# A change to a kernel

A Trainium2 kernel in Tile. Each change is traced through the code before it is run; then its result is given, and at the end why.

## The inputs

From the reference program:

~~~python
D_MODEL = 1024
BATCH = 1
SEQ = 512
DEPTH = 2
GRID_W = 64
CTX_LEN = 256
GDN_HEADS = 4
GDN_DK = 128
GDN_DV = 128
GDN_QK = GDN_HEADS * GDN_DK
GDN_V = GDN_HEADS * GDN_DV
GDN_CHUNK = 64
GDN_SHORT_CONV = 5
POOL_WINDOWS = (2, 4, 8, 16)
N_POOL = len(POOL_WINDOWS)
POOL_DIM = D_MODEL // 2
POOL_GROUP = POOL_DIM // N_POOL
E_K = GDN_QK
E_V = 2 * GDN_QK
E_GATE = E_V + GDN_V
E_POOL = E_GATE + GDN_V
E_SCAL = E_POOL + POOL_DIM
EVEN_IN = E_SCAL + 4 * GDN_HEADS
EVEN_MIX = GDN_V + POOL_DIM
SC_DIM = D_MODEL // 2
SC_WIDTH = 3
CF_DIM = D_MODEL // 2
CF_WIDTH = 31
ODD_IN = 3 * SC_DIM + 2 * CF_DIM
ODD_MIX = SC_DIM + CF_DIM
D_FF = ((8 * D_MODEL // 3 + 127) // 128) * 128
FFN_CONV = 3
ALPHA = (2 * DEPTH) ** 0.25
BETA = (8 * DEPTH) ** -0.25
LN_EPS = 1e-5
RMS_EPS = 1e-6
kernel_name = 'hybrid_gdn_pool_conv_diffusion_block'
_first_inputs = setup_inputs
_narrow_inputs = setup_inputs
~~~

The reference program's inputs, by name, type and shape:

~~~text
x: float32 [1, 512, 1024]
c: float32 [1, 1024]
ctx: float32 [1, 256, 1024]
c_ctx: float32 [1024]
ada_w: float32 [2, 1024, 6144]
ada_b: float32 [2, 6144]
ln_g: float32 [2, 2, 1024]
ln_b: float32 [2, 2, 1024]
even_w_in: float32 [1024, 2576]
even_w_out: float32 [1024, 1024]
gdn_conv_w: float32 [5, 1536]
gdn_a_log: float32 [2, 4]
gdn_dt_bias: float32 [2, 4]
gdn_norm_w: float32 [128]
pool_w: float32 [4, 128, 128]
pool_scale: float32 [512]
odd_w_in: float32 [1024, 2560]
odd_w_out: float32 [1024, 1024]
sconv_w: float32 [3, 512]
conf_conv_w: float32 [31, 512]
conf_ln_g: float32 [512]
conf_ln_b: float32 [512]
ffn_w_up: float32 [2, 1024, 5632]
ffn_conv_w: float32 [2, 3, 3, 2816]
ffn_w_down: float32 [2, 2816, 1024]
~~~

## The kernel

This version passes the check below. Parts that the changes do not touch are left out, as marked.

~~~python
import math
from contextlib import ExitStack
import concourse.bass as bass
import concourse.tile as tile
from concourse import mybir
from concourse._compat import with_exitstack
F32 = mybir.dt.float32
F32R = mybir.dt.float32r
AF = mybir.ActivationFunctionType
ALU = mybir.AluOpType
AX = mybir.AxisListType
P = 128
T = 512
C = 256
D = 1024
KD = D // P
H = 4
DFF = 2816
KF = DFF // P
NCH = 6
NCC = 2
ALPHA = 4.0 ** 0.25
LN_EPS = 1e-5
RMS_EPS = 1e-6
GW = 64
GR = T // GW
HALVES = ((0, 256), (256, 512))
WHOLE = ((0, 512),)
POOL_WINDOWS = (2, 4, 8, 16)
MUL, ADD, SUB = ALU.mult, ALU.add, ALU.subtract
PARAM_SHAPES = (
# ... lines 32 to 36 left out
EVEN_SHAPES = (("tri", (4, P)), ("par", (3, P)), ("lvl", (2, P)), ("blk", (P,)), ("rev", (P,)), ("poolw", (4, P)),
               ("id16", (16,)), ("up16", (16,)), ("low16", (16,)))
PLAN = 'b0 k0 k1 e0 q0 n0 e1 q1 v0 g0 i0 n1 v1 g1 x0 p0 p1 r1 p2 g2 w2 p3 w0 g3 w3 d0 w1 d1 a20'
NI = 3
NX = 4
SHARE = 0.4
SHARE_OUT = (0.5, 0.5)
SHARE_ODD = 0.1
SHARE_ADA = 0
SHARE_DOWN = 0.5
LAST = (4, 4)
LAST_FFN = 2
ADE = 1
LATE2 = 3
READY = (2, 2)
FIRST = (3, 3, 3)
AHEAD = 3
ADA_FFN = 4
ADA0 = 2
ADA_RATE = 2
AHEAD_ODD = 4
BANKS = (4, 4)
EVEN_RINGS = ("0", "1")
RINGS = ("001", "1")
RINGS_ODD = ("01", "1")
RINGS_ADA = ("01", "1")
# ... lines 63 to 65 left out
SHARE_EVEN = 0.1
# ... lines 67 to 69 left out
ADN = 3
REST_DVE = 0
LN_POOL = ()
LN_POOL_OUT = (3,)
LN_DVE = ()
OUT_ORDER = (0, 3, 1, 5, 6, 2, 7, 4)
FAR = 6
ODD = 'c0 c1 s0 c2 s1 c3 s2 s3'
PK, RAWS, SPLITS = 4, 4, 4
WK = [0, 1]
XB = 3
KT = 1
BUFS = dict(p0=4, p1=4, late=4, tmp=5, kc=4, vc=2, vt=5, el=4, ec=2, mg=8, inv=10, z=3, at=2, n1=2, vn=2, kd=4, s0=2, s1=2,
            oo=8, osq=1, ada=4)
def offsets(shapes):
    d, o = {}, 0
    for name, shape in shapes:
        d[name] = (o, shape)
        o += math.prod(shape)
    return d
PARAMS, EVENS = offsets(PARAM_SHAPES), offsets(EVEN_SHAPES)
def together(chains, n, each=None):
    active = []
    while chains or active:
        while chains and len(active) < n:
            active.append(chains.pop(0))
        for x in list(active):
            if next(x, 0) == 0:
                active.remove(x)
        if each:
            each()
class Kernel:
    def __init__(self, ctx, tc, a, out, dbg=None, stop=None):
        self.ctx, self.tc, self.nc, self.a, self.out = ctx, tc, tc.nc, a, out
        self.dbg = dbg or (lambda *x: None)
        self.stop = stop
        self.nl = 0
    def pool(self, name, bufs=1, psum=False, ctx=None):
        kw = {"space": bass.MemoryType.PSUM} if psum else {}
        return (ctx or self.ctx).enter_context(self.tc.tile_pool(name=name, bufs=bufs, **kw))
    def constants(self):
        nc, a = self.nc, self.a
        cp = self.cp = self.pool("const")
        self.cvec = cp.tile([P, KD, 2], F32, name="cvec")
        nc.sync.dma_start(out=self.cvec, in_=a["cvec"])
        prm = cp.tile([P, a["prm"].shape[1]], F32, name="prm")
# ... lines 116 to 124 left out
        self.ones = cp.tile([P, P], F32, name="ones")
        nc.vector.memset(self.ones, 1.0)
        self.onesn = cp.tile([P, 2], F32, name="onesn")
        nc.vector.memset(self.onesn, 1.0 / D)
        self.eps = cp.tile([P, 2], F32, name="eps")
        nc.vector.memset(self.eps[:, 0:1], LN_EPS)
        nc.vector.memset(self.eps[:, 1:2], RMS_EPS)
        self.mod = cp.tile([P, 2, 80], F32, name="mod")
        self.ada_next = 0
        self.crow_ps = None
        self.crow = cp.tile([P, D], F32, name="crow")
    def raw(self, src):
        n = src.shape[-1]
        raw = self.wp.tile([P, PK * P], F32, tag="raw", bufs=RAWS, name="w_raw")
        self.nc.sync.dma_start(out=raw[:, :n], in_=src)
        return raw[:, :n]
    def piece(self, raw, ring=None, pin=False):
        nc = self.nc
        n = raw.shape[-1]
        tile_ = ring or (lambda nm: self.wp.tile([P, PK * P], F32R, tag=nm, bufs=SPLITS, name=nm))
# ... lines 145 to 148 left out
        self.nl += self.share
        eng = nc.vector if self.nl >= 1 else nc.gpsimd
        self.nl %= 1
        r = eng.tensor_tensor(out=lo[:, :n], in0=raw, in1=hi[:, :n].bitcast(F32), op=SUB)
# ... lines 153 to 155 left out
    def raws(self, src):
        n = src.shape[-1]
        return [self.raw(src[:, k:min(n, k + PK * P)]) for k in range(0, n, PK * P)]
    def weights(self, src, ring=None):
        return [w for raw in self.raws(src) for w in self.piece(raw, ring)]
# ... lines 161 to 172 left out
        def take():
            if ps:
                return ps.pop(0)
            p = self.mm("prod_ps")
            self.gemm(p, self.weights(srcs.pop(0)), self.uh, self.ul, 0, T)
            return p
        return take
    def gemm(self, o, ws, xh, xl, c0, c1, tick=None, ks=None, pin=False, clear=True):
        nc = self.nc
        n = len(xh) if ks else len(ws)
        for k in ks or range(n):
            if tick and k % PK == 0:
                tick()
            wh, wl = ws[k]
            for i, (w, x) in enumerate(((wh, xh), (wh, xl), (wl, xh))):
                r = nc.tensor.matmul(out=o, lhsT=w, rhs=x[k][:, c0:c1], start=clear and k == i == 0,
                                     stop=k == n - 1 and i == 2, skip_group_check=pin)
                if pin:
                    self.tc.keep_in_program_order(r)
    def bank(self, rings, name):
        self.turn[rings] = t = self.turn.get(rings, -1) + 1
        r = rings[t % len(rings)]
        return self.ps.tile([P, T], F32, tag=f"bank{r}", bufs=BANKS[int(r)], name=name)
    def mm(self, name="mm"):
        return self.bank(self.rings[0], name)
    def gd(self, name="gd"):
        return self.bank(self.rings[1], name)
    def start(self, km):
        nc, a = self.nc, self.a
        with ExitStack() as ctx:
            return self.start_in(km, self.pool("start", ctx=ctx))
    def start_in(self, km, sp):
        nc, a = self.nc, self.a
        htags = [t for t in ("n1", "at", "s0", "s1", "kd", "vn", "oo") for _ in range(self.bufs[t])]
        half = lambda i, dt, nm: self.ep.tile([P, C], dt, tag=htags[i], bufs=self.bufs[htags[i]], name=nm)
        aw, xi, ci, wk = [], [], [], {}
        for g in range(4):
            for k in range(0, KD, 2):
                w = sp.tile([P, 2, T], F32, tag="aw", bufs=12, name="ada_w")
                nc.sync.dma_start(out=w, in_=a["ada0"][g, :, k:k + 2])
                aw += [w[:, 0], w[:, 1]]
            x = sp.tile([P, 2, T], F32, tag="x", bufs=XB, name="x_in")
            nc.sync.dma_start(out=x, in_=a["xT"][:, 2 * g:2 * g + 2])
            xi += [[x[:, i, c0:c1] for c0, c1 in HALVES] for i in range(2)]
            c = sp.tile([P, 2, C], F32, tag="c", bufs=XB, name="c_in")
# ... lines 218 to 225 left out
        cs = self.cp.tile([P, KD, 2], F32, name="cs")
        nc.scalar.activation(out=cs, in_=self.cvec, func=AF.Silu)
        raw, wsc = (self.ep.tile([P, C], dt, tag="z", bufs=self.bufs["z"], name=f"scal_{nm}") for nm, dt in
# ... lines 229 to 232 left out
        m0 = self.cp.tile([P, 16, 2], F32, name="m0")
# ... lines 234 to 237 left out
        def keys(k):
            for m in range(2):
                self.gemm(pre[m][0], ws[m], self.ah, self.al, 0, T, ks=(k,), pin=True)
                self.gemm(pre[m][1], ws[m], self.ch, self.cl, 0, C, ks=(k,), pin=True, clear=m == 0)
        def ada(g, ps, ks):
            for k in ks:
                q = 32 * (k % 4)
                r = nc.tensor.matmul(out=ps[q:q + 2, :], lhsT=cs[:, k, :], rhs=aw[8 * g + k],
                                     start=k < 4, stop=k >= 4, skip_group_check=True)
                self.tc.keep_in_program_order(r)
        def clear():
            ps = self.mm("ada_ps")
            nc.vector.memset(ps, 0.0)
            return ps
        ps = clear()
        for g in range(4):
            ada(g, ps, range(KD))
            rows = sp.tile([P, T], F32, tag="rows", bufs=2, name="ada_rows")
# ... lines 256 to 289 left out
    def scalars(self, ps, w, g):
        for k in (2 * g, 2 * g + 1):
            for o, xh, xl in zip(ps, (self.ah, self.ch), (self.al, self.cl)):
                for i, x in enumerate((xh, xl)):
                    r = self.nc.tensor.matmul(out=o, lhsT=w[:, k, 0:32], rhs=x[k], start=k == i == 0,
                                              stop=k == KD - 1 and i == 1)
                    self.tc.keep_in_program_order(r)
# ... lines 297 to 312 left out
    def mods(self, i0, n, name):
        t = self.cp.tile([P, n], F32, name=name)
        self.nc.vector.tensor_tensor(out=t, in0=self.mod[:, 0, i0:i0 + n], in1=self.mod[:, 1, i0:i0 + n], op=ADD)
        self.nc.vector.tensor_tensor(out=t, in0=t, in1=self.mbias[:, i0:i0 + n], op=ADD)
        return t
    def modulation(self, j, sh, sc, tag):
        nc = self.nc
        cols = self.cp.tile([P, 4, KD], F32, name=f"cols_{tag}")
        g, b = self.lng[:, j], self.lnb[:, j]
        nc.vector.scalar_tensor_tensor(out=cols[:, 0], in0=sc, scalar=1.0, in1=g, op0=ADD, op1=MUL)
        nc.vector.scalar_tensor_tensor(out=cols[:, 1], in0=sc, scalar=1.0, in1=b, op0=ADD, op1=MUL)
        nc.vector.tensor_tensor(out=cols[:, 1], in0=cols[:, 1], in1=sh, op=ADD)
        nc.vector.tensor_scalar(out=cols[:, 2], in0=g, scalar1=ALPHA, scalar2=None, op0=MUL)
        nc.vector.tensor_scalar(out=cols[:, 3], in0=b, scalar1=ALPHA, scalar2=None, op0=MUL)
        return cols
    def ln_partial(self, z, st, c0, c1, first, eng=None):
        nc = self.nc
        if not st:
            st["s1"] = self.tp.tile([P, T], F32, tag="s1", bufs=1, name="ln_s1")
            st["s2"] = self.tp.tile([P, T], F32, tag="s2", bufs=1, name="ln_s2")
        s1, s2 = st["s1"][:, c0:c1], st["s2"][:, c0:c1]
        if first:
            nc.gpsimd.tensor_copy(out=s1, in_=z[:, c0:c1])
            nc.scalar.activation(out=s2, in_=z[:, c0:c1], func=AF.Square)
            return
        eng = eng or nc.gpsimd
        eng.tensor_tensor(out=s1, in0=s1, in1=z[:, c0:c1], op=ADD)
        sq = self.tp.tile([P, T], F32, tag="sq", bufs=2, name="ln_sq")[:, c0:c1]
        nc.scalar.activation(out=sq, in_=z[:, c0:c1], func=AF.Square)
        eng.tensor_tensor(out=s2, in0=s2, in1=sq, op=ADD)
    def ln_stats(self, st, rest, c0, c1, ones, res):
# ... lines 344 to 347 left out
        def sums(x, y, last):
            for e, t in enumerate((x, y)):
                for i in range(n):
                    nc.tensor.matmul(out=pe[:, 2 * (n * e + i):2 * (n * e + i) + 2], lhsT=t[:, i * P:(i + 1) * P],
                                     rhs=ones, start=e == 0 and i == 0 and not last, stop=last,
                                     skip_group_check=True)
        def wide(x):
            d = self.tp.tile([P, 4, P], F32, tag="lnd", bufs=2, name="ln_d")
            nc.vector.tensor_tensor(out=d[:, 0:n], in0=self.ident[:, None, :].broadcast_to([P, n, P]),
                                    in1=x.broadcast_to([P, n, P]), op=MUL)
            o = self.gd("ln_w")[:, 0:w]
            nc.tensor.matmul(out=o, lhsT=self.ones, rhs=d[:, 0:n].rearrange("p a b -> p (a b)"), start=True, stop=True)
            res.append(o)
# ... lines 361 to 365 left out
        sq = self.tp.tile([P, T], F32, tag="sq", bufs=2, name="ln_sq")[:, :w]
# ... lines 367 to 371 left out
        q = self.tp.tile([P, 4, 4], F32, tag="lnq", bufs=2, name="ln_q")[:, :, 0:n]
# ... lines 373 to 383 left out
    def split(self, x, h, l, eng=None):
        nc = self.nc
        nc.scalar.copy(out=h, in_=x)
        (eng or nc.gpsimd).tensor_tensor(out=l, in0=x, in1=h.bitcast(F32), op=SUB)
    def ln_apply(self, zs, st, rest, half, cols, uh, ul):
        nc = self.nc
        c0, c1 = half
        res = []
        far = () if c0 == 0 else LN_POOL if uh is not None else LN_POOL_OUT
        yield from self.ln_stats(st, rest, c0, c1, self.onesn, res)
        for i, (x, op) in enumerate(zip(list(res), (SUB, MUL))):
            y = x
            if far:
                y = self.tp.tile([P, C], F32, tag="lnw", bufs=2, name="ln_sb")
                nc.scalar.copy(out=y, in_=x)
            for n, k in enumerate(OUT_ORDER if uh is None else range(KD)):
                z = zs[k][:, c0:c1]
                if k in far:
                    nc.gpsimd.tensor_tensor(out=z, in0=z, in1=y, op=op)
                else:
                    nc.vector.tensor_tensor(out=z, in0=z, in1=x, op=op)
                if i == 0:
                    continue
                if uh is None:
# ... lines 408 to 410 left out
                    else:
                        nc.scalar.activation(out=z, in_=z, func=AF.Identity, scale=g, bias=b)
                    nc.sync.dma_start(out=self.out[k, :, c0:c1], in_=z)
                else:
                    u = self.tp.tile([P, C], F32, tag="u", bufs=3, name="ln_u")
                    nc.scalar.activation(out=u, in_=z, func=AF.Identity, scale=self.cols[cols][:, 0, k:k + 1],
                                         bias=self.cols[cols][:, 1, k:k + 1])
                    self.split(u, uh[k][:, c0:c1], ul[k][:, c0:c1], nc.vector if k % 2 == 0 else None)
# ... lines 419 to 422 left out
    def residual(self, cols):
        for k in range(KD):
            self.nc.scalar.activation(out=self.zs[k], in_=self.zs[k], func=AF.Identity, scale=cols[:, 2, k:k + 1],
                                      bias=cols[:, 3, k:k + 1])
            yield 1
# ... lines 428 to 435 left out
        def load(m):
            return self.weights(src[m])
        def tile_(m, ws, c0, c1, tick=None, ps=None):
            if ps is None:
                ps = self.mm("out_ps")[:, c0:c1]
                self.gemm(ps, ws, xh, xl, c0, c1, tick=tick)
            nc.vector.scalar_tensor_tensor(out=zs[m][:, c0:c1], in0=ps, scalar=gt[:, m:m + 1], in1=zs[m][:, c0:c1],
                                           op0=MUL, op1=ADD)
# ... lines 444 to 479 left out
    def ffn(self, layer, gt, cols):
        nc = self.nc
        with ExitStack() as ctx:
            fp = self.pool(f"ffn{layer}", ctx=ctx)
            ring = lambda nm: fp.tile([P, T], F32R, tag="h", bufs=2 * (KF - KD), name=nm)
            temp = lambda i, nm: fp.tile([P, T], F32, tag=("acc", "hid")[i], bufs=2, name=nm)
            self.ada_tile = lambda k: fp.tile([P, T], F32, tag="ada", bufs=ADA_FFN, name="ada_w")
# ... lines 487 to 496 left out
            for m in range(KF):
# ... lines 498 to 502 left out
                acc = temp(0, "f_acc")
                nc.scalar.activation(out=acc, in_=pa, func=AF.Copy, scale=w[:, 4:5])
                av = acc.rearrange("p (r c) -> p r c", c=GW)
                sv = pa.rearrange("p (r c) -> p r c", c=GW)
                for dr in (-1, 0, 1):
                    for dc in (-1, 0, 1):
                        if dr == 0 and dc == 0:
                            continue
                        tap = 3 * (dr + 1) + dc + 1
                        r0, r1 = max(0, -dr), GR - max(0, dr)
                        q0, q1 = max(0, -dc), GW - max(0, dc)
                        o = av[:, r0:r1, q0:q1]
                        nc.vector.scalar_tensor_tensor(out=o, in0=sv[:, r0 + dr:r1 + dr, q0 + dc:q1 + dc],
                                                       scalar=w[:, tap:tap + 1], in1=o, op0=MUL, op1=ADD)
                nc.scalar.activation(out=acc, in_=acc, func=AF.Silu)
                hid = temp(1, "f_hid")
# ... lines 519 to 525 left out
            def between(m):
                if layer == 0 and self.ada_next < 80:
                    self.ada_rest(min(ADN, 80 - self.ada_next), True)
                    if self.ada_next == 80:
                        self.columns(2)
# ... lines 531 to 534 left out
    def even(self):
        nc, a = self.nc, self.a
        with ExitStack() as ctx:
            self.rings = EVEN_RINGS
            cp = self.pool("ctx", ctx=ctx)
            km = cp.tile([P, a["even_k"].shape[1]], F32, name="even_k")
# ... lines 541 to 544 left out
            self.ada_tile = lambda k: self.ep.tile([P, T], F32, tag="ada", bufs=self.bufs["ada"], name="ada_w")
            first, scal = self.start(km)
            self.ep2 = self.pool("even2", ctx=ctx)
            self.dp = ctx.enter_context(self.tc.tile_pool(name="scratch", bufs=1, space=bass.MemoryType.DRAM))
# ... lines 549 to 551 left out
            def each(i):
                def f():
                    if left[0][i] and self.ada_next < 24:
                        left[0][i] -= 1
                        self.ada_rest(1, True)
                return f
# ... lines 558 to 582 left out
    def big(self, name, tag="tmp"):
        return self.ep2.tile([P, T + 16], F32, tag=tag, bufs=self.bufs[tag], name=name)
    def t1(self, tag, name=None):
        return self.ep.tile([P, 2, P], F32, tag=tag, bufs=self.bufs[tag], name=name or tag)
    def t2(self, tag, name=None):
        return self.ep2.tile([P, 4, P], F32, tag=tag, bufs=self.bufs[tag], name=name or tag)
    def gates(self, scal):
        nc, ep = self.nc, self.ep
        sm = lambda nm: ep.tile([P, NCH, 8], F32, name=f"sc_{nm}")
# ... lines 592 to 605 left out
        nc.scalar.activation(out=t, in_=y, func=AF.Abs)
        nc.scalar.activation(out=t, in_=t, func=AF.Exp, scale=-1.0)
        nc.vector.tensor_scalar(out=z, in0=t, scalar1=2.0, scalar2=None, op0=ADD)
        nc.vector.reciprocal(out=z, in_=z)
# ... lines 610 to 616 left out
        ea = ep.tile([P, 8], F32, name="sc_ea")
# ... lines 618 to 624 left out
        nc.scalar.activation(out=e1, in_=e1, func=AF.Exp)
        nc.scalar.activation(out=e2, in_=e2, func=AF.Exp, scale=-1.0)
        nc.vector.tensor_scalar(out=e2, in0=e2, scalar1=1.0, scalar2=None, op0=ADD)
        nc.vector.reciprocal(out=e2, in_=e2)
# ... lines 629 to 635 left out
        ex = ep.tile([P, 144], F32, name="gc_ex")
# ... lines 637 to 641 left out
        self.od = ep.tile([P, 3], F32, name="odd_blocks")
        nc.vector.tensor_scalar(out=self.od, in0=self.ev, scalar1=-1.0, scalar2=1.0, op0=MUL, op1=ADD)
        self.dbg("beta", self.beta)
    def running(self):
        nc, ep = self.nc, self.ep
        big = lambda nm: self.big(nm)[0:8, 0:T]
        def reverse():
            ps = self.gd("rev_ps")
            nc.tensor.matmul(out=ps[:, 0:24], lhsT=self.rev, rhs=self.g[:, :, 4:8], start=True, stop=True)
            nc.vector.tensor_copy(out=self.g[:, :, 4:8], in_=ps[:, 0:24].rearrange("p (c h) -> p c h", h=4))
        reverse()
        one = big("run_one")
        nc.gpsimd.memset(one, 1.0)
        nc.gpsimd.memset(one.rearrange("p (b i) -> p b i", i=16)[:, :, 0:1], 0.0)
        pb = self.gd("run_out")
        for c0, c1 in ((0, NCC), (NCC, NCH)):
# ... lines 658 to 665 left out
            pr = ep.tile([8, 8, 4], F32, tag="run_pre", bufs=2, name="run_pre")[:, 0:n // 64]
# ... lines 667 to 678 left out
    def qkv(self, m, lat, con, pre=None):
# ... lines 680 to 682 left out
        for x, h, l, n in ((con, self.ch, self.cl, C), (lat, self.ah, self.al, T)):
# ... lines 684 to 687 left out
            else:
                ps = self.mm("qkv_ps")
                self.gemm(ps[:, 0:n], ws, h, l, 0, n)
            nc.scalar.activation(out=x, in_=ps[:, :n], func=AF.Copy, scale=w[:, 2:3])
            for tap in (0, 1, 3, 4):
                s = tap - 2
                o = x[:, max(0, -s):n - max(0, s)]
                nc.vector.scalar_tensor_tensor(out=o, in0=ps[:, max(0, s):n - max(0, -s)], scalar=w[:, tap:tap + 1],
                                               in1=o, op0=MUL, op1=ADD)
            nc.scalar.activation(out=x, in_=x, func=AF.Silu)
    def hb(self, ap, n=P):
        return ap.broadcast_to([*ap.shape, n])
    def mask(self, m, n=4):
        return m[:, None, :].broadcast_to([P, n, P])
    def gd4(self, name):
        return self.gd(name).rearrange("p (q n) -> p q n", q=4)
    def chunk(self, x, c, h):
        lat, con = x
        return con[h][:, c * P:(c + 1) * P] if c < NCC else lat[h][:, (c - NCC) * P:(c - NCC + 1) * P]
    def tokens(self, x, j, name):
        ps = self.gd4(name)
        for q in range(4):
            self.nc.tensor.transpose(out=ps[:, q], in_=self.chunk(x, 2 * j + q // 2, q % 2), identity=self.ident)
        return ps
    def lat(self, name, tag="tmp"):
        return [self.big(name, tag)[:, 0:T] for _ in range(2)]
    def con(self, tag):
        return [self.ep.tile([P, C], F32, tag=tag, bufs=self.bufs[tag], name=tag) for _ in range(2)]
    def small(self, name, shape, bufs=2):
        return self.ep.tile([P, *shape], F32, tag=name, bufs=bufs, name=name)
    def keys(self, p, pre):
        s = {}
        kx = s["k"] = (self.lat("kl", f"p{p}"), self.con("kc"))
        for i in range(2):
            self.qkv(4 + 2 * p + i, kx[0][i], kx[1][i], pre and pre[i])
        return s
    def decay(self, p):
# ... lines 725 to 727 left out
        for j in range(3):
            pd = self.gd4("dd_ps")
            for c in (2 * j, 2 * j + 1):
                o = pd[:, 2 * (c % 2):2 * (c % 2) + 2]
                for d in range(2):
                    r = self.t1("inv", "r")
                    nc.gpsimd.tensor_tensor(out=r, in0=self.mask(self.tri[:, d], 2),
                                            in1=self.hb(self.g[:, c, 4 * d + h0:4 * d + h0 + 2]), op=MUL)
                    nc.tensor.matmul(out=o, lhsT=self.tri[:, 2 + d], rhs=r, start=d == 0, stop=d == 1)
# ... lines 737 to 740 left out
    def systems(self, p, s):
# ... lines 742 to 746 left out
        for j in range(3):
# ... lines 748 to 754 left out
            for c in range(2):
                t = self.t1("inv", "cb_t")
                nc.gpsimd.tensor_tensor(out=t, in0=m[:, 2 * c:2 * c + 2], in1=self.mask(self.blk, 2), op=MUL)
                nc.vector.tensor_reduce(out=cb[:, 4 * j + 2 * c:4 * j + 2 * c + 2],
                                        in_=t.rearrange("p q (b c) -> p q c b", c=16), axis=AX.X, op=ADD)
# ... lines 760 to 785 left out
    def base_inverse(self, p, cb):
        nc = self.nc
        s1 = self.dp.tile([12, P, 16], F32, name=f"scr1_{p}")
# ... lines 789 to 793 left out
        nc.vector.tensor_copy(out=a2[w, 1], in_=a2[w, 0].rearrange("p r c -> p c r"))
        nc.gpsimd.memset(x, 0.0)
        nc.gpsimd.memset(x.rearrange("p d r c -> p d (r c)")[:, :, 0:256:17], 1.0)
        for r in range(14, -1, -1):
            m = 15 - r
# ... lines 799 to 806 left out
        s2 = self.dp.tile([2, 12, P, 16], F32, name=f"scr2_{p}")
        nc.scalar.dma_start(out=s2.rearrange("k q (b r) c -> (q b) k (r c)", r=16),
                            in_=o[w].rearrange("p d r c -> p d (r c)"))
        gc = self.ep.tile([P, 2, 12, 16], F32, tag="gc", bufs=2, name="gc")
        nc.scalar.dma_start(out=gc, in_=s2.rearrange("k q p c -> p k q c"))
        return gc
    def norms(self, ss):
        for s in ss:
            self.nc.scalar.activation(out=s["kn"], in_=s["kn"], func=AF.Sqrt, bias=self.eps[:, 1:2])
    def values(self, p, s):
        nc = self.nc
        vx = (self.lat("vl"), self.con("vc"))
        for i in range(2):
            self.qkv(8 + 2 * p + i, vx[0][i], vx[1][i])
        s["vt"] = []
        for j in range(3):
            ps = self.tokens(vx, j, "v_ps")
            vt = self.t2("vt")
            nc.vector.tensor_tensor(out=vt, in0=ps, in1=self.hb(s["kn"][:, 4 * j:4 * j + 4]), op=MUL)
            s["vt"].append(vt)
    def inverses(self, p, s):
        s["g"] = [self.t2("mg", "g") for _ in range(3)]
        two = lambda x, c: x[c // 2][:, 2 * (c % 2):2 * (c % 2) + 2]
        return [self.inverse(two(s["m"], c), s["gc"][:, :, 2 * c:2 * c + 2], s["bl"][:, :, 2 * c:2 * c + 2],
                             two(s["g"], c)) for c in (0, 1, 2, 5, 3, 4)]
    def inverse(self, m, gc, bl, g):
# ... lines 833 to 838 left out
        for h in range(2):
            nc.vector.scalar_tensor_tensor(out=mk(r1[:, h]), in0=gc[:, 1, h][:, None, :].broadcast_to([P, 8, 16]),
                                           scalar=bl[:, 0, h:h + 1], in1=mk(self.par[:, 0]), op0=MUL, op1=MUL)
        nc.gpsimd.tensor_tensor(out=v4(r2), in0=gk(0), in1=mk4(self.par[:, 0]), op=MUL)
        nc.gpsimd.tensor_tensor(out=v4(g), in0=gk(0), in1=mk4(self.blk), op=MUL)
        for lv in range(3):
            pt = self.gd4("it_ps")
# ... lines 846 to 855 left out
            if lv == 2:
                for a, c in ((slice(0, 64), slice(64, P)), (slice(64, P), slice(0, 64))):
                    nc.scalar.activation(out=g[a, :, c], in_=ps[a, 0:2, c], func=AF.Copy, scale=-1.0)
                break
            nc.vector.tensor_tensor(out=g, in0=g, in1=ps[:, 0:2], op=SUB)
            for h in range(2):
                nc.tensor.transpose(out=ps[:, 2 + h], in_=g[:, h], identity=self.ident)
            yield 1
            for h in range(2):
                nc.vector.scalar_tensor_tensor(out=r1[:, h], in0=ps[:, 2 + h], scalar=bl[:, lv + 1, h:h + 1],
                                               in1=self.par[:, lv + 1], op0=MUL, op1=MUL)
            (nc.gpsimd if R2 else nc.vector).tensor_tensor(out=r2, in0=g, in1=self.mask(self.par[:, lv + 1], 2), op=MUL)
    def queries(self, p, s):
        nc = self.nc
        qx = s["q"] = (self.lat("ql", f"p{p}"), None)
        for i in range(2):
            self.qkv(2 * p + i, qx[0][i], None)
        qs = s["qs"] = self.small("qss", [4, 2])
        pn = self.gd("qn_ps")
        for h in range(2):
            sq = self.big("q_sq")[:, 0:T]
            nc.scalar.activation(out=sq, in_=qx[0][h], func=AF.Square)
            for i in range(4):
                o = 2 * (2 * i + h)
                nc.tensor.matmul(out=pn[:, o:o + 2], lhsT=sq[:, i * P:(i + 1) * P], rhs=self.ones[:, 0:2], start=True,
                                 stop=True)
        for j in (1, 2):
            ps = self.gd4("kq_ps")
            for q in range(4):
                c = 2 * j + q // 2
                nc.tensor.matmul(out=ps[:, q], lhsT=self.chunk(s["k"], c, q % 2), rhs=self.chunk(qx, c, q % 2),
                                 start=True, stop=True)
            e = s["e"][j]
            nc.vector.tensor_tensor(out=e, in0=ps, in1=e, op=MUL)
        nc.vector.tensor_scalar(out=qs, in0=pn[:, 0:16].rearrange("p (c h t) -> p c h t", h=2, t=2)[:, :, :, 0],
                                scalar1=RMS_EPS * P, scalar2=RMS_EPS * RMS_EPS * P, op0=MUL, op1=ADD)
    def gd2(self, name):
        return self.gd(name)[:, 0:2 * P].rearrange("p (h n) -> p h n", h=2)
    def recurrence(self, p, s):
        s["oo"], s["kd"] = {}, {}
        return [self.direction(p, s, d) for d in range(2)]
    def direction(self, p, s, d):
        nc = self.nc
        h0 = 2 * p
        order = ((0, 1, 2, 3, 4, 5), (1, 0, 5, 4, 3, 2))
        st = None
        oo = s["oo"]
        for i in range(NCH):
            c = order[d][i]
            j, q0 = c // 2, 2 * (c % 2)
            two = lambda x: x[j][:, q0:q0 + 2]
            tri = self.mask(self.tri[:, d], 2)
            z = self.t1("z")
            nc.gpsimd.tensor_tensor(out=z, in0=two(s["g"]), in1=tri, op=MUL)
            pk = self.gd4("k_ps")
            if i < NCH - 1:
                kds = s["kd"]
                if (d, c) not in kds:
                    for h in range(2):
                        nc.tensor.transpose(out=pk[:, 2 + h], in_=self.chunk(s["k"], c, h), identity=self.ident)
                    for e in (d, 1 - d) if KT and c != order[1 - d][-1] else (d,):
                        kd = kds[e, c] = self.t1("kd")
                        for h in range(2):
                            nc.scalar.activation(out=kd[:, h], in_=pk[:, 2 + h], func=AF.Copy,
                                                 scale=self.er[e][:, c, h0 + h:h0 + h + 1])
                kd = kds.pop((d, c))
            if i == 0:
                n1 = two(s["vt"])
            else:
                for h in range(2):
                    nc.tensor.matmul(out=pk[:, h], lhsT=self.chunk(s["k"], c, h), rhs=st[:, h], start=True,
                                     stop=True)
                n1 = self.t1("n1")
                for h in range(2):
                    nc.vector.scalar_tensor_tensor(out=n1[:, h], in0=pk[:, h],
                                                   scalar=self.eg[d][:, c, h0 + h:h0 + h + 1],
                                                   in1=s["vt"][j][:, q0 + h], op0=MUL, op1=SUB)
            yield 1
            ps = self.gd4("v_ps")
            for h in range(2):
                nc.tensor.matmul(out=ps[:, h], lhsT=z[:, h], rhs=n1[:, h], start=True, stop=True)
            vn = self.t1("vn")
            for h in range(2):
                nc.scalar.activation(out=vn[:, h], in_=ps[:, h], func=AF.Copy,
                                     scale=s["b2"][i > 0][:, d, 2 * c + h:2 * c + h + 1])
            yield 1
            if i < NCH - 1:
                for h in range(2):
                    nc.tensor.matmul(out=ps[:, 2 + h], lhsT=kd[:, h], rhs=vn[:, h], start=True, stop=True)
                sn = self.t1(f"s{d}")
                if i == 0:
                    nc.vector.tensor_copy(out=sn, in_=ps[:, 2:4])
                else:
                    for h in range(2):
                        nc.vector.scalar_tensor_tensor(
                            out=sn[:, h], in0=st[:, h], scalar=self.gl[:, c, 4 * d + h0 + h:4 * d + h0 + h + 1],
                            in1=ps[:, 2 + h], op0=MUL, op1=ADD)
            if c >= NCC:
                at = self.t1("at")
                nc.gpsimd.tensor_tensor(out=at, in0=two(s["e"]), in1=tri, op=MUL)
                ps = self.gd4("o_ps")
                pq, po = ps[:, 0:2], ps[:, 2:4]
                for h in range(2):
                    nc.tensor.matmul(out=pq[:, h], lhsT=self.chunk(s["q"], c, h), rhs=st[:, h], start=True,
                                     stop=True)
                for h in range(2):
                    nc.tensor.matmul(out=po[:, h], lhsT=at[:, h], rhs=vn[:, h], start=True, stop=True)
                if c not in oo:
                    oo[c] = self.t1("oo")
                    nc.scalar.copy(out=oo[c], in_=po)
                else:
                    nc.vector.tensor_tensor(out=oo[c], in0=po, in1=oo[c], op=ADD)
                o = oo[c]
                for h in range(2):
                    nc.vector.scalar_tensor_tensor(out=o[:, h], in0=pq[:, h],
                                                   scalar=self.eg[d][:, c, h0 + h:h0 + h + 1], in1=o[:, h],
                                                   op0=MUL, op1=ADD)
            yield 1
            if i < NCH - 1:
                st = sn
    def gdn_out(self, p, s):
        so = self.small("oss", [4, 2])
        return [self.chunk_out(p, s, c, so[:, c - NCC]) for c in (3, 4, 2, 5)]
    def chunk_out(self, p, s, c, so):
        nc = self.nc
        i = c - NCC
        o = s["oo"][c]
        sq = self.t1("osq", "o_sq")
        nc.scalar.activation(out=sq, in_=o, func=AF.Square)
        nc.vector.tensor_reduce(out=so, in_=sq, axis=AX.X, op=ADD)
        nc.vector.scalar_tensor_tensor(out=so, in0=so, scalar=1.0 / P, in1=s["qs"][:, i], op0=MUL, op1=ADD)
        nc.scalar.activation(out=so, in_=so, func=AF.Sqrt)
        yield 1
        nc.vector.reciprocal(out=so, in_=so)
        nc.vector.tensor_tensor(out=o, in0=o, in1=self.hb(so), op=MUL)
        ps = self.gd4("ot_ps")
        for h in range(2):
            nc.tensor.transpose(out=ps[:, h], in_=o[:, h], identity=self.ident)
        yield 1
        sl = slice(i * P, (i + 1) * P)
        for h in range(2):
            g = self.gate[2 * p + h][:, sl]
            nc.vector.scalar_tensor_tensor(out=g, in0=ps[:, h], scalar=self.normw, in1=g, op0=MUL, op1=MUL)
    def gating(self, h):
        ps = self.mm("gate_ps")
        self.gemm(ps, self.weights(self.a["even_in"][12 + h]), self.ah, self.al, 0, T)
        self.gate[h] = self.big("gate", "late")[:, 0:T]
        self.nc.scalar.activation(out=self.gate[h], in_=ps, func=AF.Silu)
    def pooling(self, g):
        nc = self.nc
        w = POOL_WINDOWS[g]
        ws = self.weights(self.a["even_in"][16 + g])
        ps = self.mm("pool_ps")
        self.gemm(ps, ws, self.ah, self.al, 0, T)
        b = self.big("pool_b")
        nc.gpsimd.memset(b[:, 0:8], 0.0)
        nc.gpsimd.memset(b[:, T + 8:T + 16], 0.0)
        nc.scalar.copy(out=b[:, 8:T + 8], in_=ps)
        s, n, step = b, T + 16, 1
        while step < w:
            q = self.big("pool_q")
            nc.gpsimd.tensor_tensor(out=q[:, 0:n - step], in0=s[:, 0:n - step], in1=s[:, step:n], op=ADD)
            s, n, step = q, n - step, 2 * step
        o = self.big("pool_o", "p0")[:, 0:T]
        u = 8 - w // 2
        nc.vector.scalar_tensor_tensor(out=o, in0=s[:, u:u + T], scalar=1.0 / w, in1=b[:, 8:T + 8], op0=MUL, op1=SUB)
        for t0, n, i0 in ((0, w // 2, 0), (T - w // 2 + 1, w // 2 - 1, 8)):
            if n:
                e = o[:, t0:t0 + n]
                nc.vector.tensor_tensor(out=e, in0=s[:, u + t0:u + t0 + n], in1=self.inv[:, g, i0:i0 + n], op=MUL)
                nc.vector.tensor_tensor(out=e, in0=e, in1=b[:, 8 + t0:8 + t0 + n], op=SUB)
        return o
    def pool_out(self, g, o):
        nc = self.nc
        ps = self.mm("pool_y")
        nc.tensor.matmul(out=ps, lhsT=self.poolw[:, g], rhs=o, start=True, stop=True)
        nc.scalar.activation(out=o, in_=ps, func=AF.Copy, scale=self.pools[:, g:g + 1])
    def odd(self):
        nc, a = self.nc, self.a
        self.share = SHARE_ODD
        self.rings = RINGS_ODD
        with ExitStack() as ctx:
            op = self.pool("odd", ctx=ctx)
            onesc = op.tile([P, 2], F32, name="onesc")
            nc.gpsimd.memset(onesc, 1.0 / 512)
            mh, ml = self.ah, self.al
            st = {}
            cz = []
            ring = lambda nm: op.tile([P, T], F32R, tag="w1", bufs=4 * max(LAST[1], FIRST[1] - 1), name=nm)
            cols = dict(c=lambda g: (16 + g, 12 + g), s=lambda g: (4 + g, 8 + g, g))
            take = self.products([a["odd_in"][i] for w in ODD.split() for i in cols[w[0]](int(w[1]))], ring, FIRST[1])
            def head(g):
                pb, pa = take(), take()
                sg = op.tile([P, T], F32, tag="sg", bufs=2, name="conf_sg")
                nc.scalar.activation(out=sg, in_=pb, func=AF.Sigmoid)
                nc.vector.tensor_tensor(out=pa, in0=sg, in1=pa, op=MUL)
                z = op.tile([P, T + 15], F32, tag="cz", bufs=2, name="conf_in")
                nc.gpsimd.memset(z[:, 0:15], 0.0)
                nc.scalar.copy(out=z[:, 15:15 + T], in_=pa)
                w = self.cconv[:, g]
                y = op.tile([P, T], F32, name=f"conf_y{g}")
                nc.scalar.activation(out=y, in_=pa, func=AF.Copy, scale=w[:, 15:16])
                far = op.tile([P, T], F32, tag="far", bufs=1, name="conf_far")
                nc.scalar.activation(out=far, in_=z[:, 0:T], func=AF.Copy, scale=w[:, 0:1])
                for tap in range(1, FAR):
                    f = op.tile([P, T], F32, tag="tap", bufs=2, name="conf_tap")
                    nc.scalar.activation(out=f, in_=z[:, tap:tap + T], func=AF.Copy, scale=w[:, tap:tap + 1])
                    nc.gpsimd.tensor_tensor(out=far, in0=far, in1=f, op=ADD)
                return pa, y, far
            def taps(g, x, part):
                pa, y, far = x
                w = self.cconv[:, g]
                rest = [t for t in range(FAR, 31) if t != 15]
                for tap in rest[:len(rest) // 2] if part == 0 else rest[len(rest) // 2:]:
                    d = tap - 15
                    o = y[:, max(0, -d):T - max(0, d)]
                    nc.vector.scalar_tensor_tensor(out=o, in0=pa[:, max(0, d):T - max(0, -d)], scalar=w[:, tap:tap + 1],
                                                   in1=o, op0=MUL, op1=ADD)
                if part == 0:
                    return
                nc.gpsimd.tensor_tensor(out=y, in0=y, in1=far, op=ADD)
                cz.append(y)
                if g < 3:
                    self.ln_partial(y, st, 0, T, g == 0)
            def short(g):
                pc, ph = take(), take()
                sg = op.tile([P, T], F32, tag="sg", bufs=2, name="sc_sg")
                nc.scalar.copy(out=sg, in_=pc)
                nc.vector.tensor_tensor(out=ph, in0=sg, in1=ph, op=MUL)
                pb = take()
                for _ in range(LATE2):
                    next(self.late, 0)
                w = self.sconv[:, g]
                y = op.tile([P, T], F32, tag="sy", bufs=2, name="sc_y")
                nc.scalar.activation(out=y, in_=ph, func=AF.Copy, scale=w[:, 1:2])
                nc.vector.scalar_tensor_tensor(out=y[:, 1:T], in0=ph[:, 0:T - 1], scalar=w[:, 0:1], in1=y[:, 1:T],
                                               op0=MUL, op1=ADD)
                nc.vector.scalar_tensor_tensor(out=y[:, 0:T - 1], in0=ph[:, 1:T], scalar=w[:, 2:3], in1=y[:, 0:T - 1],
                                               op0=MUL, op1=ADD)
                nc.vector.tensor_tensor(out=y, in0=y, in1=pb, op=MUL)
                self.split(y, mh[g], ml[g])
            x = head(0)
            for g in range(4):
                taps(g, x, 0)
                if g:
                    short(g - 1)
                n = head(g + 1) if g < 3 else None
                taps(g, x, 1)
                x = n
            short(3)
            res = []
            together([self.ln_stats(st, cz[3], 0, T, onesc, res)], 1)
            pm, pr = res
            for g in range(4):
                y = cz[g]
                nc.vector.tensor_tensor(out=y, in0=y, in1=pm, op=SUB)
                nc.vector.tensor_tensor(out=y, in0=y, in1=pr, op=MUL)
                nc.scalar.activation(out=y, in_=y, func=AF.Silu, scale=self.clg[:, g:g + 1], bias=self.clb[:, g:g + 1])
                self.split(y, mh[4 + g], ml[4 + g], nc.vector)
            self.dbg("mix1h", mh)
            self.rings = RINGS
            self.out_proj(a["odd_out"], KD, mh, ml, self.gt_m1, 2, self.uh, self.ul, ahead=AHEAD_ODD, ring=ring,
                          first=[a["ffn_up"][1, i * KF] for i in range(READY[1])])
    def columns(self, part):
        if part == 0:
            m = self.mods(8, 16, "mod_0")
            self.cols[0] = self.modulation(0, m[:, 0:8], m[:, 8:16], "f0")
        if part == 1:
            self.gt_f0 = self.mods(24, 8, "mod_1")
        if part == 2:
            m = self.mods(32, 48, "mod_2")
            self.cols[1] = self.modulation(1, m[:, 0:8], m[:, 8:16], "m1")
            self.gt_m1, self.gt_f1 = m[:, 16:24], m[:, 40:48]
            self.cols[2] = self.modulation(2, m[:, 24:32], m[:, 32:40], "f1")
    def run(self):
        nc, a = self.nc, self.a
        self.share = SHARE_EVEN
        self.late = iter(())
        self.ready = []
        self.cols = {}
        self.constants()
        self.bufs = BUFS
        pa = self.pool("a")
        self.ah = [pa.tile([P, T], F32R, name=f"ah{k}") for k in range(KD)]
        self.al = [pa.tile([P, T], F32R, name=f"al{k}") for k in range(KD)]
        self.wp = self.pool("w")
        self.ps = self.pool("ps", psum=True)
        self.turn = {}
        self.even()
        if self.stop == "even":
            return
        self.rings = RINGS
        up = self.pool("u")
        self.uh = [up.tile([P, T], F32R, name=f"uh{k}") for k in range(KD)]
        self.ul = [up.tile([P, T], F32R, name=f"ul{k}") for k in range(KD)]
        self.tp = self.pool("tmp")
        zp = self.pool("z")
        self.zs = [zp.tile([P, T], F32, name=f"z{k}") for k in range(KD)]
        for k in range(KD):
            nc.sync.dma_start(out=self.zs[k], in_=a["xT"][:, k])
            nc.scalar.activation(out=self.zs[k], in_=self.zs[k], func=AF.Copy, scale=ALPHA)
        self.gt_m0 = self.mods(0, 8, "mod_g")
        with ExitStack() as ctx:
            ap = self.pool("ada", ctx=ctx)
            self.ada_tile = lambda k: ap.tile([P, T], F32, tag="ada", bufs=6, name="ada_w")
            def between(m):
                if self.ada_next < 24:
                    self.ada_rest(min(ADE, 24 - self.ada_next))
                    if self.ada_next >= 24:
                        self.columns(0)
            ring = lambda nm: ap.tile([P, T], F32R, tag="w", bufs=4 * LAST[0], name=nm)
            self.out_proj(a["even_out"], KD, self.ah, self.al, self.gt_m0, 0, self.uh, self.ul,
                          ahead=AHEAD, ring=ring, between=between,
                          first=[a["ffn_up"][0, i * KF] for i in range(READY[0])])
        self.dbg("xm0", self.zs)
        if self.stop == "mix0":
            return
        self.ffn(0, lambda: self.gt_f0, 1)
        self.dbg("xf0", self.zs)
        if self.stop == "ffn0":
            return
        self.odd()
        self.dbg("xm1", self.zs)
        if self.stop == "mix1":
            return
        self.ffn(1, lambda: self.gt_f1, None)
@with_exitstack
def body(ctx: ExitStack, tc: tile.TileContext, a, out, dbg=None, stop=None):
    Kernel(ctx, tc, a, out, dbg, stop).run()
def layout(inputs):
    import numpy as np
    f = {k: np.asarray(v) for k, v in inputs.items()}
    cc = np.ascontiguousarray
    def cols(w):
        return cc(w.reshape(-1, P).T)
    def tiles(w):
        k, m = w.shape
        return cc(w.reshape(k // P, P, m // P, P).transpose(2, 1, 0, 3).reshape(m // P, P, k))
    d = {}
    d["xT"] = cc(f["x"][0].T.reshape(KD, P, T).transpose(1, 0, 2))
    d["ctxT"] = cc(f["ctx"][0].T.reshape(KD, P, C).transpose(1, 0, 2))
    d["cvec"] = cc(np.stack([cols(f["c"][0]), cols(f["c_ctx"])], -1))
    d["crow"] = cc(f["c"])
    w0, w1 = f["ada_w"]
    sh, sc = w0[:, :D].reshape(KD, P, 4, 256), w0[:, D:2 * D].reshape(KD, P, 4, 256)
    d["ada0"] = cc(np.concatenate([sh, sc], -1).transpose(2, 1, 0, 3))
    d["ada1"] = cc(np.concatenate([w0[:, 2 * D:], w1], 1).T.reshape(80, P, D))
    d["even_in"] = tiles(f["even_w_in"][:, :2560])
    d["w_scal"] = cc(f["even_w_in"][:, 2560:].reshape(KD, P, 16).transpose(1, 0, 2))
    d["even_out"] = tiles(np.roll(f["even_w_out"], 512, 0))
    d["odd_in"] = tiles(f["odd_w_in"])
    d["odd_out"] = tiles(f["odd_w_out"])
    d["ffn_up"] = cc(np.stack([tiles(w) for w in f["ffn_w_up"]]))
    d["ffn_down"] = cc(np.stack([tiles(w) for w in f["ffn_w_down"]]))
    i, j = np.arange(P)[:, None], np.arange(P)[None, :]
    one = np.float32
    wide = lambda x: np.broadcast_to(x.reshape(1, -1), (P, x.size))
    lv, pr, ev = [], [], []
    for s in (16, 32, 64):
        lv.append((i // (2 * s) == j // (2 * s)) & (i // s != j // s))
        pr.append((i // s == j // s) & np.where((i // s) % 2 == 0, j <= i, j >= i))
        ev.append((i // s) % 2 == 0)
    inv = np.ones((4, 16), one)
    for g, w in enumerate(POOL_WINDOWS):
        for n in range(w // 2):
            inv[g, n] = one(1) / one(n + w // 2)
        for n in range(w // 2 - 1):
            t = T - w // 2 + 1 + n
            inv[g, 8 + n] = one(1) / one(T - (t - w // 2))
    sel = np.zeros((P, 2), one)
    for q in range(4):
        sel[32 * q, 0] = sel[32 * q + 1, 1] = 1
    v = dict(
        ident=i == j, sel2=sel, mb0=cols(f["ada_b"][0, :2 * D]),
        gconv=f["gdn_conv_w"].T.reshape(12, P, 5).transpose(1, 0, 2), alog=wide(f["gdn_a_log"]),
        dtb=wide(f["gdn_dt_bias"]), ev=np.concatenate(ev, 1),
        mbias=cols(np.concatenate([f["ada_b"][0, 2 * D:], f["ada_b"][1]])),
        lng=cols(f["ln_g"].reshape(-1)), lnb=cols(f["ln_b"].reshape(-1)),
        sconv=f["sconv_w"].T.reshape(4, P, 3).transpose(1, 0, 2),
        cconv=f["conf_conv_w"].T.reshape(4, P, 31).transpose(1, 0, 2), clg=cols(f["conf_ln_g"]),
        clb=cols(f["conf_ln_b"]), fconv=f["ffn_conv_w"].reshape(2, 9, KF, P).transpose(3, 0, 2, 1),
        normw=f["gdn_norm_w"][:, None], pools=cols(f["pool_scale"]), inv=wide(inv),
        tri=np.stack([i <= j, i >= j, i > j, i < j], 1), par=np.stack(pr, 1), lvl=np.stack(lv[:2], 1),
        blk=i // 16 == j // 16, rev=i + j == P - 1, poolw=f["pool_w"].transpose(1, 0, 2),
        id16=i % 16 == j[:, :16], up16=i % 16 < j[:, :16], low16=i % 16 > j[:, :16],
    )
    pack = lambda shapes: cc(np.concatenate([v[n].reshape(P, -1) for n, _ in shapes], 1, dtype=one))
    d["prm"], d["even_k"] = pack(PARAM_SHAPES), pack(EVEN_SHAPES)
    return d
def kernel(**inputs):
    import concourse.bacc as bacc
    import numpy as np
    from concourse.bass_utils import run_bass_kernel_spmd
    nc = bacc.Bacc("TRN2", target_bir_lowering=False, num_devices=1)
    arrays, aps = {}, {}
    for name, x in layout(inputs).items():
        arrays[f"in_{name}"] = x
        aps[name] = nc.dram_tensor(f"in_{name}", x.shape, mybir.dt.from_np(x.dtype), kind="ExternalInput").ap()
    out = nc.dram_tensor("out_0_dram", (KD, P, T), F32, kind="ExternalOutput").ap()
    with tile.TileContext(nc) as tc:
        body(tc, aps, out)
    r = run_bass_kernel_spmd(nc, [arrays], core_ids=[0])
    y = r.results[0]["out_0_dram"]
    return np.ascontiguousarray(y.reshape(1, D, T).transpose(0, 2, 1))
~~~

## The check

Each version is built for the chip and then run in the instruction-level simulator with its race detector on. The run must end, and the outputs must be finite and agree with the reference within bounds. A version can fail by a data race, a semaphore race, a deadlock, NaN or inf, wrong values, a read of memory that it has not written, or a refusal by the build. The simulator fills memory that was never written with NaN and refuses most reads of bytes that still belong to an earlier tile. Tile gives a tile its slot at its first write; tiles of one tag take their slots in the order in which the code first writes them, while other ready work may be reordered; a deadlock over slots is found when the kernel is built. The race detector takes semaphore waits and drains, with what follows from them, as order. Queue order serves between TensorE's matmuls and transposes, except in the row-tile case below; on another engine it does not order a compute instruction's write after an earlier compute instruction's read, whatever the distance. It also counts as data races, when nothing orders them, two engines on one PSUM bank and 32-partition quadrant, reads included; two matmuls from different row tiles of one tiling mode into one bank and quadrant; and two Pool instructions in which different Q7 cores both read or both write the same 16 partitions, the cores being counted from each operand's start partition. A wait on an engine's compute instruction covers its earlier compute instructions. Most reads of SBUF or PSUM bytes last written under another tensor's name are refused, padding included.

## Change 1, to the kernel above

~~~diff
--- before.py
+++ after.py
@@ -1058,9 +1058,8 @@
                 far = op.tile([P, T], F32, tag="far", bufs=1, name="conf_far")
                 nc.scalar.activation(out=far, in_=z[:, 0:T], func=AF.Copy, scale=w[:, 0:1])
                 for tap in range(1, FAR):
-                    f = op.tile([P, T], F32, tag="tap", bufs=2, name="conf_tap")
-                    nc.scalar.activation(out=f, in_=z[:, tap:tap + T], func=AF.Copy, scale=w[:, tap:tap + 1])
-                    nc.gpsimd.tensor_tensor(out=far, in0=far, in1=f, op=ADD)
+                    nc.gpsimd.scalar_tensor_tensor(out=far, in0=z[:, tap:tap + T], scalar=w[:, tap:tap + 1], in1=far,
+                                                   op0=MUL, op1=ADD)
                 return pa, y, far
             def taps(g, x, part):
                 pa, y, far = x
~~~

### Trace

1. The diff has one hunk, in `head(g)` of `odd`. Removed: the tile `f` (tag "tap", bufs=2, [P, 512] F32), a ScalarE Copy with per-partition scale into it, and a Pool `tensor_tensor` add into `far`. Added: one Pool `scalar_tensor_tensor` with `out=far`, `in0=z[:, tap:tap + T]`, `scalar=w[:, tap:tap + 1]`, `in1=far`, MUL then ADD. Tag "tap" disappears from pool "odd". No PSUM bank is touched by the new line.

2. Values. `FAR = 6`, so taps 1 to 5 run. Before: f = z[tap:tap+512]·w[tap], far += f. After: far = z[...]·w[tap] + far. First trip: z columns 1..512; third trip: 3..514; last: 5..516. `z` has T + 15 = 527 columns, so all are in bounds. The product and sum are the same arithmetic in fp32, apart possibly from one rounding. Tap 0 initialises `far` on ScalarE from z[0:512]. Values agree with the earlier form.

3. Who writes `z`? `nc.gpsimd.memset(z[:, 0:15], 0.0)` writes columns 0..14 and `nc.scalar.copy(out=z[:, 15:15 + T], in_=pa)` writes 15..526. Together they cover all 527. The read of 1..516 meets no unwritten byte. The ScalarE write to z and the Pool read now cross engines; Tile derives that dependency from tile access history and emits the semaphore. `w` is `self.cconv[:, g]`, a slice of the parameter tile loaded by DMA; tap 1..5 lie inside 31 columns. Its slicing line is in the omitted part of constants, but the same expression `w[:, tap:tap + 1]` feeds the removed ScalarE scale and VectorE scalars.

4. In-place use: out and in1 are both `far`, exactly aligned, same shape [128, 512]. The elementwise order reads each element before writing it. The removed add also had out and in0 both `far`. Two successive Pool operations: tap 2 reads and writes what tap 1 wrote. All operands start at partition 0, so core k serves partitions 16k..16k+15 in each; no different cores meet on one partition. Read-after-write on the same engine and the write-after-read are tracked by Tile, which emits waits for RAW, WAR and WAW.

5. Is the new instruction legal on Pool? The question is whether the engine accepts a `scalar_tensor_tensor` with a pointer scalar. PSUM is excluded: z, far and w are all SBUF, so the rule that GpSimd cannot touch PSUM is met. Every other printed `scalar_tensor_tensor` is issued as `nc.vector.scalar_tensor_tensor`, with no exception; those at conv taps read PSUM, which forces VectorE there. But others read SBUF only: `cols[:, 0]` in `modulation`, `r1[:, h]` from gc in `inverse`, and `pool_o` from s and b in `pooling`, the last beside Pool adds. Pool in the printed lines issues tensor_tensor, tensor_copy and memset only. The Trainium skill does not say whether the opcode exists on Pool: its GPSIMD page names `TENSOR_TENSOR`, `tensor_copy`, `memset`, `iota` and a partition-axis `tensor_reduce`, and describes a software dispatch table by opcode. Its list of common operations does not include it, though it is not presented as complete. This place remains open, leaning neither on a rule for refusal nor on one for acceptance.

6. Slots. "far" has bufs=1. `head(g+1)` is called between `taps(g, x, 0)` and `taps(g, x, 1)`; the latter reads far of g by `nc.gpsimd.tensor_tensor(out=y, in0=y, in1=far, op=ADD)`. So far of g+1 would be first written, in code order, before far of g is last read. In the tracing order: x=head(0) writes far0; taps(0,x,0); n=head(1) writes far1 in the same slot; then taps(0,x,1) reads far0. Does this deadlock? far1's first write must wait for far0's release, which depends on the Pool add into y0. That add depends on far0 and y0's VectorE taps, not on far1. With the scheduler reordering ready work, ScalarE's tap-0 write waits while the Pool add goes ahead. Previously, instructions on Pool after the write were also stalled on the same condition, so the graph of edges into that release is unchanged; the new Pool ops depend on far1, z1 and the parameter slice `w`. No cycle arises.

7. "cz" has bufs=2. z of g was read by ScalarE taps, now by ScalarE tap 0 and the five Pool reads. z of g+2 waits for the Pool reads of z of g; those precede and depend on nothing later. Tag "tap" removal frees 4 KiB, so space is eased.

8. ScalarE loses five instructions per group. Its semaphores are generated by Tile, so no hand-written wait is left behind.

9. Weighing: values, bounds, initialisation, slots and ordering close. The riskiest access is the Pool `scalar_tensor_tensor` itself, where legality is the sole open place; a three-operand form with a pointer scalar, avoided everywhere else on Pool even for SBUF-only operands, could be refused at build. Were it accepted, the memset-plus-copy coverage of `z` and Tile's tracking close the rest. The forecast leans to a refusal by the build, with a pass as the alternative.

Verdict before the run: the build refuses it (chance of passing: 42 in 100).

### Result

The version was refused by the build.

~~~text
ValueError: I-7981: Engine Pool is invalid for TensorScalarPtr instruction. Must be DVE. A scalar_tensor_tensor runs only on the Vector engine (DVE), and the compiler refuses the program. Use nc.vector.scalar_tensor_tensor
  line 1183, in body: Kernel(ctx, tc, a, out, dbg, stop).run()
  line 1176, in run: self.odd()
  line 1096, in odd: x = head(0)
  line 1061, in head: nc.gpsimd.scalar_tensor_tensor(out=far, in0=z[:, tap:tap + T], scalar=w[:, tap:tap + 1], in1=far,
~~~

## Trying a fix

Steps 5 and 9 named this fault: I-7981 rejects the `nc.gpsimd.scalar_tensor_tensor` into `far` (line 1061, `head(0)`), since TensorScalarPtr must be on DVE. The fused tap needs VectorE, which keeps `f` and its ScalarE copy gone. No other printed Pool call has this form.

~~~diff
--- before.py
+++ after.py
@@ -1059,5 +1059,5 @@
                 nc.scalar.activation(out=far, in_=z[:, 0:T], func=AF.Copy, scale=w[:, 0:1])
                 for tap in range(1, FAR):
-                    nc.gpsimd.scalar_tensor_tensor(out=far, in0=z[:, tap:tap + T], scalar=w[:, tap:tap + 1], in1=far,
+                    nc.vector.scalar_tensor_tensor(out=far, in0=z[:, tap:tap + T], scalar=w[:, tap:tap + 1], in1=far,
                                                    op0=MUL, op1=ADD)
                 return pa, y, far
~~~

The same opcode already accumulates into `y` on VectorE with a scalar from `w`, and every operand here is in SBUF from partition 0, so the refusal should go. The risk is the single slot of "far": the five taps of group g+1 are written before the last read of group g's `far`. They wait on the new tile's ScalarE write, while the earlier group's VectorE taps do not, so ready work can pass them. A pass is likely. Chance of passing: 92 in 100.

The patched version passed the check.

The run confirms that the build accepts the fused taps on VectorE and that the outputs agree, with the single slot of "far" giving no deadlock; it was not run on a chip. The patch cures the fault, keeps the fusion and drops `f`. It gives up the change's placement on Pool.

## Why change 1 failed

The rule that decides the case comes from the build's message: this fused instruction form runs only on the Vector engine. Where the operands lie does not matter, so having all of them in SBUF did not help. Before the change the scaling was a ScalarE `activation` and the Pool had a plain `tensor_tensor` add, a form that the build accepts there.

On a chip. The build refuses this version, so no program exists and nothing reaches a chip.

The trace in hindsight. The forecast leaned the right way. Step 5 decided it: it isolated the engine as the one open place, and noted that SBUF-only uses stay on `nc.vector` too. The forecast rested on that pattern, and the message settles it.

Step 5's "Pool in the printed lines issues tensor_tensor, tensor_copy and memset only" fits the printed calls. The refused build tested none of the steps on `z`, `far` and slots. The patched version ran with the same tap arithmetic and the same reads of `z`, which bears out step 2 and what step 3 says of the bytes of `z`; its taps are on VectorE, so what steps 3 and 4 say of Pool reads and successive Pool taps stays untested.

To carry over. When a change moves an operation to another engine, check that this instruction form exists there, before its data: a `scalar_tensor_tensor` is refused on the Pool engine, while this kernel's plain `tensor_tensor` adds on SBUF operands are accepted.
